# A change to a kernel

A Trainium2 kernel in Tile. Each change is traced through the code before it is run; then its result is given, and at the end why.

## The inputs

From the reference program:

~~~python
D_MODEL = 1024
BATCH = 1
SEQ = 256
DEPTH = 2
HEAD_DIM = 64
N_ATTN_HEADS = 8
N_KV_GROUPS = 2
GQA_RATIO = N_ATTN_HEADS // N_KV_GROUPS
ATTN_WIDTH = N_ATTN_HEADS * HEAD_DIM
N_MLP_GROUPS = 8
MLP_WIDTH = N_MLP_GROUPS * HEAD_DIM
MIX_WIDTH = ATTN_WIDTH + MLP_WIDTH
KV_WIDTH = N_KV_GROUPS * HEAD_DIM
N_BRANCH = 3
GATE_WIDTH = N_ATTN_HEADS * N_BRANCH
IN_SIZES = [ATTN_WIDTH] + [KV_WIDTH] * 6 + [GATE_WIDTH, MLP_WIDTH, MLP_WIDTH]
IN_WIDTH = ATTN_WIDTH + 6 * KV_WIDTH + GATE_WIDTH + 2 * MLP_WIDTH
ROT_DIM = HEAD_DIM // 4
ROPE_THETA = 500000.0
CMP_LEN = 32
CMP_STRIDE = 16
CMP_HIDDEN = 256
SEL_LEN = 64
N_SELECT = 16
WINDOW = 512
Q_BLOCK = 128
CHUNK = 128
D_FF = 2816
CONV_WIDTH = 3
PLE_DIM = 256
NORM_EPS = 1e-6
NEG = -1e30
FORCED = 1e9
kernel_name = "hybrid_nsa_gmlp_convffn_trunk"
_drawn_inputs = setup_inputs
def setup_inputs(seed: int = 0) -> dict:
    key = jax.random.key(seed)
    ks = jax.random.split(key, 32)
    L = DEPTH
    def nrm(k, shape, scale):
        return jax.random.normal(k, shape, dtype=jnp.float32) * scale
    def gain(k, shape):
        return 1.0 + nrm(k, shape, 0.05)
    return {
        "x": nrm(ks[0], (BATCH, SEQ, D_MODEL), 1.0),
        "p": nrm(ks[1], (DEPTH, BATCH, SEQ, PLE_DIM), 1.0),
        "pre_mix_g": gain(ks[2], (L, D_MODEL)),
        "w_in": nrm(ks[3], (L, D_MODEL, IN_WIDTH), D_MODEL ** -0.5),
        "cmp_pe": nrm(ks[4], (L, 2, CMP_LEN, HEAD_DIM), 0.1),
        "cmp_w1": nrm(ks[5], (L, 2, CMP_LEN * HEAD_DIM, CMP_HIDDEN), (CMP_LEN * HEAD_DIM) ** -0.5),
        "cmp_b1": nrm(ks[6], (L, 2, CMP_HIDDEN), 0.02),
        "cmp_w2": nrm(ks[7], (L, 2, CMP_HIDDEN, HEAD_DIM), CMP_HIDDEN ** -0.5),
        "cmp_b2": nrm(ks[8], (L, 2, HEAD_DIM), 0.02),
        "gmlp_ln_g": gain(ks[9], (L, MLP_WIDTH)),
        "gmlp_ln_b": nrm(ks[10], (L, MLP_WIDTH), 0.02),
        "gmlp_ws": nrm(ks[11], (L, N_MLP_GROUPS, CHUNK, CHUNK), 0.5 * CHUNK ** -0.5),
        "gmlp_bs": 1.0 + nrm(ks[12], (L, N_MLP_GROUPS, CHUNK), 0.1),
        "attn_out_g": gain(ks[13], (L, ATTN_WIDTH)),
        "mlp_out_g": gain(ks[14], (L, MLP_WIDTH)),
        "w_o": nrm(ks[15], (L, MIX_WIDTH, D_MODEL), MIX_WIDTH ** -0.5),
        "post_mix_g": gain(ks[16], (L, D_MODEL)),
        "pre_ffn_g": gain(ks[17], (L, D_MODEL)),
        "w_up": nrm(ks[18], (L, D_MODEL, 2 * D_FF), D_MODEL ** -0.5),
        "conv_w": nrm(ks[19], (L, CONV_WIDTH, 2 * D_FF), CONV_WIDTH ** -0.5),
        "conv_b": nrm(ks[20], (L, 2 * D_FF), 0.02),
        "w_down": nrm(ks[21], (L, D_FF, D_MODEL), D_FF ** -0.5),
        "post_ffn_g": gain(ks[22], (L, D_MODEL)),
        "ple_norm_g": gain(ks[23], (L, D_MODEL)),
        "w_ple_gate": nrm(ks[24], (L, D_MODEL, D_MODEL), D_MODEL ** -0.5),
        "w_ple_proj": nrm(ks[25], (L, PLE_DIM, D_MODEL), PLE_DIM ** -0.5),
    }
def setup_inputs(seed=0):
    import zlib
    import numpy as np
    out = dict(_drawn_inputs(seed))
    spreads = {}
    factors = {'cmp_b1': 3.416, 'gmlp_ln_g': 5.071, 'gmlp_ln_b': 23.874, 'ple_norm_g': 7.337}
    for name, (base, spread) in spreads.items():
        noise = np.random.default_rng([zlib.crc32(name.encode()), seed]).standard_normal(out[name].shape)
        drawn = base * np.exp(spread * noise) if base else spread * noise
        out[name] = __import__('jax').numpy.asarray(drawn.astype(out[name].dtype))
    for name, factor in factors.items():
        out[name] = (out[name] * factor).astype(out[name].dtype)
    return out
~~~

## The kernel

This version passes the check below. Parts that the changes do not touch are left out, as marked.

~~~python
from contextlib import ExitStack
import numpy as np
import concourse.bass as bass
import concourse.tile as tile
from concourse import mybir
from concourse._compat import with_exitstack
F32 = mybir.dt.float32
F32R = mybir.dt.float32r
BF = mybir.dt.bfloat16
AF = mybir.ActivationFunctionType
ALU = mybir.AluOpType
P = 128
L = 2
S = 256
D = 1024
NF = 22
EPS = 1e-6
NEG = -1e30
QCOLS = [h * 64 + d for j in range(4) for h in (j, j + 4) for d in range(64)]
HEADS = [h for j in range(4) for h in (j, j + 4)]
GCOLS = [h * 3 + b for b in range(3) for h in HEADS]
C_KV = list(range(512, 768)) + list(range(768, 896)) + list(range(1024, 1152))
C_Q = QCOLS
C_V = list(range(896, 1024)) + list(range(1152, 1280)) + [1280 + c for c in GCOLS]
C_U = list(range(1304, 1816))
C_G = list(range(1816, 2328))
PAR = {}
# ... lines 28 to 31 left out
NPAR = _o
NGAIN = 24
ROW = {}
_o = 0
for _n, _w in (("ln_g", 512), ("ln_b", 512), ("post_mix", 1024), ("pre_ffn", 1024), ("post_ffn", 1024)):
    ROW[_n] = (_o, _w)
    _o += _w
NROW = _o
CST = {}
_o = 0
for _n, _w in (("cos", 32), ("sin", 32), ("ccos", 16), ("csin", 16), ("mask", 256), ("cmask", 32),
               ("cones", 32), ("blk", 8), ("fold", 128), ("ident", 128)):
    CST[_n] = (_o, _w)
    _o += _w
NCST = _o
CHUNKS = []
CHUNKS += [(k, 2048) for k in (("KV", 0), ("KV", 1), ("Q", 0), ("Q", 1), ("G", 0), ("G", 1), ("w1", 0, 0), ("w1", 0, 1),
                               ("U", 0), ("U", 1), ("w1", 1, 0), ("w1", 1, 1))]
CHUNKS += [(("V", 0), 1120), (("V", 1), 1120)]
CHUNKS += [(("wo", i), 2048) for i in (2, 3, 0, 1)]
CHUNKS += [(("proj",), 2048)]
LAG = 7
TAIL = 3
FFN = []
_d = 0
for _f in range(NF):
    FFN.append(("up", _f))
    if _f >= LAG and (_f - LAG) % 2 == 1 and _d < 11 - TAIL:
        FFN.append(("down", _d))
        _d += 1
FFN += [("down", i) for i in range(_d, 11)]
CHUNKS += [(k, 2048) for k in FFN]
CHUNKS += [(("gate", n, i), 2048) for n in range(2) for i in range(2)]
NCH = len(CHUNKS)
CIDX = {c[0]: i for i, c in enumerate(CHUNKS)}
COFF = []
_o = 0
for _l in range(L):
    for _k, _w in CHUNKS:
        COFF.append(_o)
        _o += P * _w
WTOT = _o
HL_BUFS = 5
RAW_BUFS = 3
M_BUFS = 16
G_BUFS = 6
QX = 7
WU = 9
NUP = 0
XA = 3
TK = (0, 0, 0)
AX = (3, 0)
HK = (1, 2, 6, 8, 13)
EL, TL, VL = 1, 2, 3
EV = 4
FL = [1.0] * 20
@with_exitstack
def tile_trunk(ctx: ExitStack, tc: tile.TileContext, x, pT, wst, par, rows, wsT, cst, out):
    nc = tc.nc
    E = ctx.enter_context
    keep = E(tc.tile_pool(name="keep", bufs=1))
    rawp = E(tc.tile_pool(name="rawp", bufs=RAW_BUFS))
    hlp = E(tc.tile_pool(name="hlp", bufs=HL_BUFS))
    parp = E(tc.tile_pool(name="parp", bufs=2))
    mp = E(tc.tile_pool(name="mp", bufs=M_BUFS))
    gp = E(tc.tile_pool(name="gp", bufs=G_BUFS))
    x0p = E(tc.tile_pool(name="x0p", bufs=1))
    kp = E(tc.tile_pool(name="kp", bufs=1))
    x1p = E(tc.tile_pool(name="x1p", bufs=1))
    sm = E(tc.tile_pool(name="sm", bufs=16))
    psp = E(tc.tile_pool(name="psp", bufs=8, space=bass.MemoryType.PSUM))
    E(tc.manual_schedule())
    cnt = [0]
    def nm(s):
        cnt[0] += 1
        return f"{s}_{cnt[0]}"
    def m(cols=512, dt=F32):
        return mp.tile([P, cols], dt, tag="m", name=nm("m"))
    def grow():
        return gp.tile([P, 512], F32, tag="g", name=nm("g"))
    def ps():
        return psp.tile([P, 512], F32, tag="ps", name=nm("ps"))
    def small(c=1):
        return sm.tile([P, c], F32, tag=f"s{c}", name=nm("s"), bufs={1: 16, 2: 16, 6: 2, 8: 6}.get(c, 4 if c < 48 else 2))
    raws, hls = {}, {}
    st = {"dma": 0, "split": 0, "col": 0, "old": 0, "due": 0, "l": 0}
    finished = set()
    pend = []
    NT = L * NCH
    def emit_dma(parts=1):
        i = st["dma"]
        if i >= NT:
            return
        w = CHUNKS[i % NCH][1]
        r = rawp.tile([P, 2048], F32, tag="raw", name=nm("raw"))
        src = wst[COFF[i]:COFF[i] + P * w].rearrange("(p c) -> p c", p=P)
# ... lines 128 to 145 left out
    def split_high():
# ... lines 147 to 149 left out
        if a == 0:
            hls[i] = hlp.tile([P, 2, 2048], F32R, tag="hl", name=nm("hl"))
# ... lines 152 to 156 left out
        if b == w:
            st["col"] = 0
            st["split"] += 1
    def split_low():
        i, a, b, last, g = pend.pop(0)
        r, t = raws[i], hls[i]
        hi = t[:, 0, a:b].bitcast(F32)
        if g is None:
            nc.vector.tensor_tensor(t[:, 1, a:b], r[:, a:b], hi, op=ALU.subtract)
        else:
            nc.vector.scalar_tensor_tensor(t[:, 1, a:b], r[:, a:b], g, hi, op0=ALU.mult, op1=ALU.subtract)
        if last:
            raws.pop(i)
            emit_dma()
    def can_split():
        return st["split"] < NT and st["split"] - st["old"] < HL_BUFS
    def tick():
        st["due"] += 512
        while st["due"] > 0:
            if pend:
                split_low()
            if not can_split():
                st["due"] = 0
                return
            split_high()
            st["due"] -= pend[-1][2] - pend[-1][1]
    def wget(l, key, upto=2048):
        i = l * NCH + CIDX[key]
        while st["split"] < i or st["split"] == i and st["col"] < upto:
            assert can_split(), (key, st)
            split_high()
        while pend and (pend[0][0] < i or pend[0][0] == i and pend[0][1] < upto):
            split_low()
        return hls[i]
    def wdone(l, *keys):
        for key in keys:
            finished.add(l * NCH + CIDX[key])
        while st["old"] in finished:
            hls.pop(st["old"])
            st["old"] += 1
    h = keep.tile([P, 2, D], F32, name="h")
    cs = keep.tile([P, NCST], F32, name="cs")
    pts = {}
    def load_par(l):
        pts[l] = parp.tile([P, NPAR], F32, tag="par", name=nm("par"))
        nc.sync.dma_start(pts[l], par[l])
    def load_row(l, name):
        o, w = ROW[name]
        g = [grow() for _ in range(w // 512)]
        for i, v in enumerate(g):
            nc.sync.dma_start(v, rows[l, o + i * 512:o + (i + 1) * 512].partition_broadcast(P))
        return g
    o, w = CST["ident"]
    pts[0] = parp.tile([P, NPAR], F32, tag="par", name=nm("par"))
    nc.sync.dma_start(cs[:, o:o + w], cst[:, o:o + w])
    start_x = [(t, n) for t in range(2) for n in range(2)]
    raw0 = rawp.tile([P, 2048], F32, tag="raw", name=nm("raw"))
# ... lines 214 to 225 left out
    def C(n):
        o, w = CST[n]
        return cs[:, o:o + w]
    ident = C("ident")
    nhalf = keep.tile([P, 1], F32, name="nhalf")
    nc.vector.memset(nhalf, -0.5)
    junk = keep.tile([P, 512], BF, name="junk")
    sc = keep.tile([P, 2, 128], F32, name="sc")
    def new_x0():
        return x0p.tile([P, 2, 8, S], F32R, tag="x0", name=nm("X0"))
# ... lines 236 to 246 left out
    def rstd_of(ss, n):
# ... lines 248 to 254 left out
        return r
    def xpose(src, X, k0, t):
        b = ps()
        for c in range(4):
            nc.tensor.transpose(b[:, c * P:(c + 1) * P], src[:, c * P:(c + 1) * P], ident)
        bv = b.rearrange("p (k t) -> p k t", k=4)
        hi = X[:, 0, k0:k0 + 4, t * P:(t + 1) * P]
        nc.scalar.activation(hi, bv, AF.Copy)
        nc.vector.tensor_tensor(X[:, 1, k0:k0 + 4, t * P:(t + 1) * P], bv, hi.bitcast(F32), op=ALU.subtract)
# ... lines 264 to 274 left out
    def xpose2(y, X, t):
        for n in range(2):
            xpose(y[n], X, 4 * n, t)
    def hrow(t):
        return [h[:, t, n * 512:(n + 1) * 512] for n in range(2)]
    def post_update(t, banks, gb):
        ss = small(2)
        tmp = [m(), m()]
# ... lines 283 to 301 left out
    def G(n, i=None):
        o, w = PAR[n]
        return pts[st["l"] if i is None else i][:, o:o + w]
    wz = m(512, BF)
    nc.vector.memset(wz, 0.0)
    wb = ps()
    def warm_up(n):
        for _ in range(n):
            nc.tensor.matmul(wb, wz[:, 0:P], wz, start=True, stop=True)
    warm_up(WU)
    rs = [None, None]
    for l in range(L):
        st["l"] = l
        early = x1p.tile([P, 4, 1024], F32, tag="x1", name=nm("early"))
        kT = kp.tile([P, 2, 2, 528], F32R, tag="kt", name=nm("kT"))
        F = early[:, 0].rearrange("p (c t) -> p c t", c=4)
        def win(key, t, done, w=512, hooks={}):
            box = []
            def unit(k):
                if k == 0:
                    box.append(ps())
                c0 = (k % 4) * w
                W = wget(l, (key, k // 4), c0 + w)
                mm3(box[0][:, :w], X0, k, t, (W[:, 0, c0:c0 + w], W[:, 1, c0:c0 + w]), k == 0, k == 7)
                if k % 4 == 3 and t == 1:
                    wdone(l, (key, k // 4))
                if k == 7:
                    done(box.pop())
                if k in hooks:
                    hooks[k]()
            return [(w / 800.0, lambda k=k: unit(k)) for k in range(8)]
        todo = []
        due = [0.0, 0.0]
        def run(units, ticks=True):
            for c, u in units:
                u()
                due[1] += c if ticks else 0.0
                while due[1] >= 0.64:
                    due[1] -= 0.64
                    tick()
        def fill(c):
            due[0] += c
            while todo and due[0] > 0:
                due[0] -= todo[0][0]
                run([todo.pop(0)])
            due[0] = min(due[0], 0.0)
        def drain():
            fill(1e6)
            due[0] = 0.0
        def d4(z):
            return z.rearrange("p (n s d) -> p n s d", n=8, s=2)
        def heads_evac(z, t, o, n0):
            v = d4(z)
            nc.scalar.activation(v[:, :, 0, :], o.rearrange("p (n d) -> p n d", n=8), AF.Copy, scale=rs[t])
            rope(v[:, n0:, 0, :], 8 - n0, C("cos")[:, t * 16:(t + 1) * 16], C("sin")[:, t * 16:(t + 1) * 16])
            nc.vector.tensor_copy(v[:, :, 1, :], v[:, :, 0, :])
        def k_trans(t, z):
            b = ps()
            for c in range(4):
                trans(b[:, c * P:(c + 1) * P], z[:, c * P:(c + 1) * P])
            b2 = ps()
            for gi in range(2):
                for i, br in enumerate((0, 1) if t == 0 else (1, 0)):
                    c = 4 + br * 2 + gi
                    trans(b2[:, (gi * 2 + i) * P:(gi * 2 + i + 1) * P], z[:, c * P:(c + 1) * P])
            bv = b.rearrange("p (c t) -> p c t", c=4)
            nc.scalar.activation(F[0:64, :, t * P:(t + 1) * P], bv[0:64], AF.Copy)
            if t == 0:
                nc.scalar.activation(F[64:128, :, 0:127], bv[64:128, :, 1:128], AF.Copy)
            else:
                nc.scalar.activation(F[64:128, :, 127:255], bv[64:128], AF.Copy)
            o0 = 256 if t == 0 else 0
            b2v = b2.rearrange("p (g c) -> p g c", g=2)
            hi = kT[:, 0, :, o0:o0 + 256]
            nc.scalar.activation(hi, b2v, AF.Copy)
            nc.vector.tensor_tensor(kT[:, 1, :, o0:o0 + 256], b2v, hi.bitcast(F32), op=ALU.subtract)
        q2 = [None, None]
        def q_trans(t, z):
            q2[t] = [m(512, F32R), m(512, F32R)]
            bs = [ps(), ps()]
            for i in range(8):
                trans(bs[i // 4][:, (i % 4) * P:(i % 4 + 1) * P], z[:, i * P:(i + 1) * P])
            for half in range(2):
                qv = q2[t][half]
                nc.scalar.activation(qv, bs[half], AF.Copy)
                nc.vector.tensor_tensor(qv[64:128], bs[half][64:128], qv[64:128].bitcast(F32), op=ALU.subtract)
        zkv = [early[:, 1], early[:, 2]]
        zq = early[:, 3]
        kv = [win("KV", t, lambda o, t=t: heads_evac(zkv[t], t, o, 4)) for t in range(2)]
        if l == 0:
            def first(t, n):
                xpose(hrow(t)[n], X0, 4 * n, t)
            first(0, 0)
            first(0, 1)
            run(kv[0][0:2])
            first(1, 0)
            run(kv[1][0:2])
            run(kv[0][2:3] + kv[1][2:3])
            first(1, 1)
            run(kv[0][3:4] + kv[1][3:4])
            rs[0] = norm_stat(0)
            run(kv[0][4:5] + kv[1][4:5])
            rs[1] = norm_stat(1)
            for k in range(5, 8):
                run(kv[0][k:k + 1] + kv[1][k:k + 1])
        else:
            run(kv[0][:QX])
            xpose2(hrow(1), X0, 1)
            run(kv[0][QX:])
        ln = load_row(l, "ln_g") + load_row(l, "ln_b")
        ws = load_ws(l)
        if l == 0:
            run(win("Q", 0, lambda o: heads_evac(zq, 0, o, 0), hooks={2: lambda: k_trans(0, zkv[0]),
                                                                      5: lambda: k_trans(1, zkv[1])}))
        else:
            run(kv[1][:6])
            k_trans(0, zkv[0])
            run(kv[1][6:])
            run(win("Q", 0, lambda o: heads_evac(zq, 0, o, 0), hooks={5: lambda: k_trans(1, zkv[1])}))
        vn = [m(), m()]
        ug = [None, None]
        def gmlp_v(t, o):
            v = m()
            nc.scalar.activation(v, o, AF.Gelu_apprx_tanh, scale=rs[t])
            return v
        def gmlp_ln(t, v):
            bst = small(6)
            nc.vector.bn_stats(bst, v)
            mv = small(2)
            nc.vector.bn_aggr(mv, bst)
            ve = small()
            nc.vector.tensor_scalar(ve, mv[:, 1:2], EPS, None, op0=ALU.add)
            r = small()
            nc.gpsimd.tensor_tensor(r, ve, nhalf, op=ALU.pow)
            nc.vector.tensor_scalar(v, v, mv[:, 0:1], r, op0=ALU.subtract, op1=ALU.mult)
            nc.vector.tensor_tensor(v, v, ln[0], op=ALU.mult)
            for i in range(2):
                nc.vector.tensor_tensor(
                    vn[i].rearrange("p (g c d) -> p g c d", g=4, c=2)[:, :, t, :],
                    v[:, i * 256:(i + 1) * 256].rearrange("p (g d) -> p g d", g=4),
                    ln[1][:, i * 256:(i + 1) * 256].rearrange("p (g d) -> p g d", g=4), op=ALU.add)
        def gmlp_u(t, o):
            ug[t] = m()
            nc.scalar.activation(ug[t], o, AF.Gelu_apprx_tanh, scale=rs[t])
        Xc = [None, None]
        def cmp_x(kv):
            xf = m()
            pe = G("pe")[:, kv * 16:(kv + 1) * 16]
            Xc[kv] = [m(512, F32R), m(512, F32R)]
            xv = xf.rearrange("p (e g n) -> p e g n", e=16, g=2)
            nc.gpsimd.memset(xv[:, :, :, 15:16], 0.0)
            for half in range(2):
                src = F[:, 2 * kv:2 * kv + 2, 16 * half:16 * half + 240].rearrange(
                    "p g (n e two) -> p e g n two", e=8, two=2)[:, :, :, :, 0]
                pv = pe[:, half * 8:(half + 1) * 8].unsqueeze(2).unsqueeze(3).to_broadcast([P, 8, 2, 15])
                nc.vector.tensor_tensor(xv[:, half * 8:(half + 1) * 8, :, 0:15], src, pv, op=ALU.add)
            for half in range(2):
                v = Xc[kv][half].rearrange("p (e s c) -> p e s c", e=8, s=2)
                sv = xf[:, half * 256:(half + 1) * 256].rearrange("p (e c) -> p e c", e=8)
                nc.scalar.activation(v[:, :, 0, :], sv, AF.Copy)
                nc.vector.tensor_tensor(v[:, :, 1, :], sv, v[:, :, 0, :].bitcast(F32), op=ALU.subtract)
        yc = [None, None]
        def cmp_w1(kv):
            box = []
            def unit(j):
                if j == 0:
                    box.append(ps())
                o = box[0]
                for i in range(4 * j, 4 * j + 4):
                    W = wget(l, ("w1", kv, i // 8), (i % 8) * 256 + 256)
                    xs = Xc[kv][i // 8][:, (i % 8) * 64:(i % 8) * 64 + 64]
                    for s in range(2):
                        nc.tensor.matmul(o[0:64, 0:256], xs, W[:, s, (i % 8) * 256:(i % 8) * 256 + 256],
                                         start=(i == 0 and s == 0), stop=(i == 15 and s == 1))
                if j % 2 == 1:
                    wdone(l, ("w1", kv, j // 2))
                if j == 3:
                    yc[kv] = m()
                    nc.scalar.activation(yc[kv][0:64, 0:256], o[0:64, 0:256], AF.Copy)
                    box.pop()
            return [(0.86, lambda j=j: unit(j)) for j in range(4)]
        def cmp_hid(kv, y):
            o = ps()
            n = 32 if kv == 0 else 128
            hh = m()
            for c in range(2):
                nc.tensor.matmul(o[:, c * P:c * P + n], y[0:64, c * P:(c + 1) * P], C("fold")[0:64, 0:n],
                                 start=True, stop=True)
            for c in range(2):
                nc.scalar.activation(hh[:, c * P:c * P + n], o[:, c * P:c * P + n], AF.Gelu_apprx_tanh,
                                     bias=G("b1")[:, kv * 2 + c:kv * 2 + c + 1])
            return hh
        zv = [None, None]
        gates = small(48)
        def gate_of(t):
            return gates[:, t * 24:(t + 1) * 24]
        def v_evac(t, o):
            zv[t] = m()
            nc.scalar.activation(zv[t][:, 0:280], o[:, 0:280], AF.Copy, scale=rs[t])
            nc.scalar.activation(gate_of(t), zv[t][:, 256:280], AF.Tanh, scale=0.5)
            nc.gpsimd.tensor_scalar(gate_of(t), gate_of(t), 0.5, 0.5, op0=ALU.mult, op1=ALU.add)
        active = []
        def advance():
            for g in list(active):
                if next(g, 0) == 0:
                    active.remove(g)
        def advance_last():
            next(active[-1])
        def finish():
            while active:
                advance()
        def half_stat(src):
            ss = small(2)
            square_mean(src, ss[:, 0:1])
            r = rstd_of(ss, 1)
            yield 1
            nc.vector.tensor_scalar(src, src, r, None, op0=ALU.mult)
        scr = [None]
        A = [dict(sums=small(16)) for _ in range(2)]
        def att_S(t, hp):
            gi = hp % 2
            at = A[t]
            qq = q2[t][hp // 4][:, (hp % 4) * P:(hp % 4 + 1) * P]
            b = ps()
            if t == 0:
                sp = m()
                sx, p = sp[:, 0:256], sp[:, 256:512]
            else:
                if hp == 0:
                    scr[0] = x0p.tile([P, 8, 512], F32, tag="x0", name=nm("scr"))
                sx, p = scr[0][:, hp % 2], scr[0][:, 2 + hp % 3]
            mn = small(2)
            c0 = 256 if t == 0 else 0
            for i in range(2):
                nc.tensor.matmul(b[:, c0:512], qq, kT[:, i, gi, c0:512], start=(i == 0), stop=(i == 1))
            if t == 0:
                srcs = [b[:, 256:384], b[:, 384:512]]
                dst = [sx[:, 0:128], sx[:, 128:256]]
                msk = C("mask")[:, 0:128]
            else:
                win1 = b[:, 0:128]
                srcs = [b[:, 128:384].rearrange("p (b c) -> p b c", b=2),
                        bass.AP(tensor=win1.tensor, offset=win1.offset,
                                ap=[list(win1.ap[0]), [384, 2], [1, 128]])]
                dst = [sx[:, i * 256:(i + 1) * 256].rearrange("p (b c) -> p b c", b=2) for i in range(2)]
                msk = C("mask").rearrange("p (b c) -> p b c", b=2)
            for i in range(2):
                nc.vector.tensor_tensor_reduce(dst[i], srcs[i], msk, -0.125, 3e38, ALU.add, ALU.min,
                                               mn[:, i:i + 1])
            at["s", hp] = sx, mn, p
        def att_E(t, hp):
            at = A[t]
            sx, mn, p = at.pop(("s", hp))
            n = 128 if t == 0 else 256
            for i in range(2):
                nc.scalar.activation(p[:, i * n:(i + 1) * n], sx[:, i * n:(i + 1) * n], AF.Exp, scale=-1.0,
                                     bias=mn[:, i:i + 1], accum_out=at["sums"][:, i * 8 + hp:i * 8 + hp + 1])
            at["p", hp] = p
        def att_T(t, hp):
            at = A[t]
            p = at.pop(("p", hp))
            nb = 2 if t == 0 else 4
            b = ps()
            for i in range(nb):
                nc.tensor.transpose(b[:, i * P:(i + 1) * P], p[:, i * P:(i + 1) * P], ident)
            pT_ = m() if t == 0 else scr[0][:, 5 + hp % 2]
            if t == 0 or hp % 4 < EV:
                nc.scalar.activation(pT_[:, 0:nb * P], b[:, 0:nb * P], AF.Copy)
            else:
                nc.vector.tensor_copy(pT_[:, 0:nb * P], b[:, 0:nb * P])
            at["pt", hp] = pT_
        def att_V(t, hp):
            at = A[t]
            gi = hp % 2
            if hp % 4 == 0:
                at["ob"] = ps()
            ob = at["ob"]
            pT_ = at.pop(("pt", hp))
            for br in range(2):
                o = ob[:, br * 256 + (hp % 4) * 64:br * 256 + (hp % 4) * 64 + 64]
                c0 = br * 128 + gi * 64
                if t == 0:
                    nc.tensor.matmul(o, pT_[:, br * P:(br + 1) * P], zv[0][:, c0:c0 + 64], start=True, stop=True)
                else:
                    for i, kt in enumerate((1, 0)):
                        nc.tensor.matmul(o, pT_[:, (br * 2 + i) * P:(br * 2 + i + 1) * P], zv[kt][:, c0:c0 + 64],
                                         start=(i == 0), stop=(i == 1))
        def att_O(t, q0):
            at = A[t]
            ob = at.pop("ob")
            yield 1
            if q0 == 0:
                at["ao"] = m()
            cf = small(8)
            cv = cf.rearrange("p (b n) -> p b n", b=2)
            sums = at["sums"].rearrange("p (b n) -> p b n", b=2)[:, :, q0:q0 + 4]
            nc.vector.reciprocal(cv, sums)
            gt = gate_of(t).rearrange("p (b n) -> p b n", b=3)[:, 1:3, q0:q0 + 4]
            nc.vector.tensor_tensor(cv, cv, gt, op=ALU.mult)
            tmp = m() if t == 0 else scr[0][:, 7]
            nc.vector.tensor_tensor(tmp.rearrange("p (n d) -> p n d", n=8), ob.rearrange("p (n d) -> p n d", n=8),
                                    cf.unsqueeze(2).to_broadcast([P, 8, 64]), op=ALU.mult)
            nc.vector.tensor_tensor(at["ao"][:, q0 * 64:q0 * 64 + 256], tmp[:, 0:256], tmp[:, 256:512], op=ALU.add)
        def att_C(t):
            at = A[t]
            b = ps()
            for hp in range(8):
                qq = q2[t][hp // 4][:, (hp % 4) * P:(hp % 4 + 1) * P]
                nc.tensor.matmul(b[:, hp * 32:(hp + 1) * 32].rearrange("p (i n) -> p i n", i=2), qq,
                                 kT[:, :, hp % 2, 512:528], start=True, stop=True)
            sv = sc[:, t].rearrange("p (h n) -> p h n", h=8)
            bv = b[:, 0:256].rearrange("p (h i n) -> p h i n", h=8, i=2)
            nc.vector.tensor_tensor(sv, bv[:, :, 0], C("cmask")[:, t * 16:(t + 1) * 16].unsqueeze(1).to_broadcast(
                [P, 8, 16]), op=ALU.add)
            nc.vector.tensor_tensor(sv, sv, bv[:, :, 1], op=ALU.add)
        def att_cmp(t):
            at = A[t]
            s3 = sc[:, t].rearrange("p (h n) -> p h n", h=8)
            mx = small(8)
            nc.vector.tensor_reduce(mx, s3, axis=mybir.AxisListType.X, op=ALU.max)
            nc.vector.tensor_tensor(s3, s3, mx.unsqueeze(2).to_broadcast([P, 8, 16]), op=ALU.subtract)
            yield 1
            nc.scalar.activation(sc[:, t], sc[:, t], AF.Exp, scale=0.125)
            yield 1
            on = C("cones")[:, t * 16:(t + 1) * 16].unsqueeze(1).to_broadcast([P, 8, 16])
            nc.vector.tensor_tensor(s3, s3, on, op=ALU.mult)
            s8 = small(8)
            nc.vector.tensor_reduce(s8, s3, axis=mybir.AxisListType.X, op=ALU.add)
            nc.vector.tensor_scalar(s8, s8, 1e-30, None, op0=ALU.max)
            c8 = small(8)
            nc.vector.reciprocal(c8, s8)
            nc.vector.tensor_tensor(c8, c8, gate_of(t)[:, 0:8], op=ALU.mult)
            nc.vector.tensor_tensor(s3, s3, c8.unsqueeze(2).to_broadcast([P, 8, 16]), op=ALU.mult)
            yield 1
            b = ps()
            nc.tensor.transpose(b[:, 0:P], sc[:, t], ident)
            at["pc"] = m()
            nc.vector.tensor_copy(at["pc"][:, 0:P], b[:, 0:P])
        def att_out(t):
            at = A[t]
            oc = ps()
            nc.tensor.matmul(oc, at["pc"][:, 0:P], vbd[0], start=True, stop=True)
            nc.vector.tensor_tensor(at["ao"], at["ao"], oc, op=ALU.add)
            yield 1
            yield from half_stat(at["ao"])
            yield 1
            xpose(at.pop("ao"), X1, 0, t)
            at.clear()
        mixo = {}
        def wo_unit(t, k, n):
            if t not in mixo:
                mixo[t] = [ps(), ps()]
            c0 = (k % 2) * 1024 + n * 512
            W = wget(l, ("wo", k // 2), c0 + 512)
            mm3(mixo[t][n], X1, k, t, (W[:, 0, c0:c0 + 512], W[:, 1, c0:c0 + 512]), k == 4, k == 3)
        def steps(hooks, early_s):
            seq = [(t, hp) for t in range(2) for hp in range(8)]
            for i in range(16 + VL):
                if early_s <= i < 16:
                    att_S(*seq[i])
                if 0 <= i - EL < 16:
                    att_E(*seq[i - EL])
                if 0 <= i - TL < 16:
                    att_T(*seq[i - TL])
                advance()
                if i in hooks:
                    hooks[i]()
                fill(FL[i])
                if 0 <= i - VL < 16:
                    t, hp = seq[i - VL]
                    att_V(t, hp)
                    if hp % 4 == 3:
                        active.append(att_O(t, hp - 3))
                        advance_last()
        kc = [None]
        def cmp_k(hid):
            kc[0] = m()
            v = kc[0]
            oc = ps()
            for c in range(2):
                nc.tensor.matmul(oc[0:32, 0:64], hid[:, c * P:c * P + 32], G("w2")[:, c * 64:(c + 1) * 64],
                                 start=(c == 0), stop=(c == 1))
            nc.vector.tensor_tensor(v[0:32, 0:64], oc[0:32, 0:64], G("b2")[0:32, 0:64], op=ALU.add)
            rope(v[0:32, 0:64].rearrange("p (n d) -> p n d", n=1), 1, C("ccos")[0:32], C("csin")[0:32], p=32)
            nc.vector.tensor_copy(v[0:32, 64:128], v[0:32, 0:64])
        def cmp_kT():
            oc = ps()
            trans(oc[:, 0:32], kc[0][0:32, 0:128])
            ocv = oc[:, 0:32].rearrange("p (g n) -> p g n", g=2)
            nc.scalar.activation(kT[:, 0, :, 512:528], ocv, AF.Copy)
            nc.vector.tensor_tensor(kT[:, 1, :, 512:528], ocv, kT[:, 0, :, 512:528].bitcast(F32), op=ALU.subtract)
        vbd = [None]
        def cmp_v(hid):
            oc = ps()
            for c in range(2):
                nc.tensor.matmul(oc[:, 0:64], hid[:, c * P:(c + 1) * P], G("w2")[:, 128 + c * 64:128 + (c + 1) * 64],
                                 start=(c == 0), stop=(c == 1))
            vc = m()
            nc.vector.tensor_tensor(vc[:, 0:64], oc[:, 0:64], G("b2")[:, 64:128], op=ALU.add)
            vbd[0] = m()
            nc.vector.tensor_tensor(vbd[0].rearrange("p (b d) -> p b d", b=8),
                                    vc[:, 0:64].unsqueeze(1).to_broadcast([P, 8, 64]),
                                    C("blk").unsqueeze(2).to_broadcast([P, 8, 64]), op=ALU.mult)
        gv = [None, None]
        hid = [None, None]
        def put(d, i, v):
            d[i] = v
        run(win("Q", 1, lambda o: heads_evac(zq, 1, o, 0), hooks={3: lambda: q_trans(0, zq)}))
        run(win("G", 0, lambda o: put(gv, 0, gmlp_v(0, o)), hooks={3: lambda: q_trans(1, zq)}))
        run(win("G", 1, lambda o: put(gv, 1, gmlp_v(1, o)), hooks={1: lambda: cmp_x(0)}))
        run(cmp_w1(0))
        run(win("U", 0, lambda o: gmlp_u(0, o),
                hooks={0: lambda: cmp_x(1), 1: lambda: put(hid, 0, cmp_hid(0, yc[0])), 3: lambda: gmlp_ln(0, gv[0]),
                       5: lambda: cmp_k(hid[0]), 6: lambda: gmlp_ln(1, gv[1])}))
        run(cmp_w1(1))
        run(win("U", 1, lambda o: gmlp_u(1, o),
                hooks={0: lambda: cmp_kT(), 1: lambda: put(hid, 1, cmp_hid(1, yc[1])), 3: lambda: att_C(0),
                       4: lambda: cmp_v(hid[1]), 5: lambda: (att_C(1), att_S(0, 0)), 6: lambda: att_S(0, 1)}))
        mixb = [None, None]
        def mixing():
            for i in range(2):
                mixb[i] = ps()
                for gg in range(4):
                    nc.tensor.matmul(mixb[i][:, gg * P:(gg + 1) * P], ws[i][:, gg * P:(gg + 1) * P],
                                     vn[i][:, gg * P:(gg + 1) * P], start=True, stop=True)
        def mixed(t):
            for i in range(2):
                ov = mixb[i].rearrange("p (g c d) -> p g c d", g=4, c=2)
                bs = G("bs")[:, i * 4:(i + 1) * 4].unsqueeze(2).to_broadcast([P, 4, 64])
                dst = mlp[t][:, i * 256:(i + 1) * 256].rearrange("p (g d) -> p g d", g=4)
                mx = m()[:, 0:256].rearrange("p (g d) -> p g d", g=4)
                nc.vector.tensor_tensor(mx, ov[:, :, t, :], bs, op=ALU.add)
                nc.vector.tensor_tensor(dst, mx, dst, op=ALU.mult)
            yield 1
            yield from half_stat(mlp[t])
            yield 1
            if t == 1:
                gpost.extend(load_row(l, "post_mix"))
                gffn.extend(load_row(l, "pre_ffn"))
            xpose(mlp[t], X1, 4, t)
            todo.extend(w_o(t, 4))
        pp = {}
        ppt = []
        pf = grow()
        nc.sync.dma_start(pf, pT[l])
        ph, pl = m(512, F32R), m(512, F32R)
        def p_split():
            nc.scalar.activation(ph, pf, AF.Copy)
            nc.vector.tensor_tensor(pl, pf, ph.bitcast(F32), op=ALU.subtract)
        def proj(t, n):
            W = wget(l, ("proj",))
            o = ps()
            for k in range(2):
                xh = ph[:, k * 256 + t * P:k * 256 + (t + 1) * P]
                xl = pl[:, k * 256 + t * P:k * 256 + (t + 1) * P]
                c0 = k * 1024 + n * 512
# ... lines 758 to 761 left out
            if not ppt:
                ppt.append(kp.tile([P, 4, 512], F32, tag="kt", name=nm("pp")))
            pp[t, n] = ppt[0][:, t * 2 + n]
            nc.scalar.activation(pp[t, n], o, AF.Copy, scale=0.5)
            if (t, n) == (1, 1):
                wdone(l, ("proj",))
        mlp = ug
        X1 = x1p.tile([P, 2, 8, S], F32R, tag="x1", name=nm("X1"))
        todo += win("V", 0, lambda o: v_evac(0, o), 280)
        todo += win("V", 1, lambda o: v_evac(1, o), 280)
        def w_o(t, k0, outer=False, hooks={}):
            def unit(k, n):
                wo_unit(t, k, n)
                if t == 1 and k % 2 == 1 and n == 1:
                    wdone(l, ("wo", k // 2))
                if (k, n) in hooks:
                    hooks[k, n]()
            kn = [(k, n) for k in range(k0, k0 + 4) for n in range(2)]
            if outer:
                kn.sort(key=lambda v: v[1])
            return [(0.64, lambda k=k, n=n: unit(k, n)) for k, n in kn]
        gpost, gffn = [], []
        steps({0: mixing, HK[0]: lambda: active.append(mixed(0)), HK[1]: lambda: active.append(mixed(1)),
               HK[2]: lambda: active.append(att_cmp(0)), HK[3]: lambda: active.append(att_cmp(1)),
               HK[4]: lambda: active.append(att_out(0))}, 2)
        finish()
        p_split()
        active.append(att_out(1))
        for _ in range(3):
            advance()
        drain()
        def mix_update(t):
            post_update(t, mixo[t], gpost)
            r = norm_stat(t)
            y = [m(), m()]
            for n in range(2):
                nc.vector.scalar_tensor_tensor(y[n], h[:, t, n * 512:(n + 1) * 512], r, gffn[n],
                                               op0=ALU.mult, op1=ALU.mult)
            return y
        run(w_o(0, 0, hooks={AX: advance}), TK[0])
        ya = mix_update(0)
        X0 = new_x0()
        run(w_o(1, 0, True, hooks={(XA, 1): lambda: xpose2(ya, X0, 0)}), TK[1])
        yb = mix_update(1)
        for t in range(2):
            for n in range(2):
                proj(t, n)
                if TK[2]:
                    tick()
                    tick()
        gT = {}
        cw = G("conv_w")
        cb = G("conv_b")
        def up_mm(f, o, t0, t1):
            W = wget(l, ("up", f))
            for s in range(2):
                ov = o[:, s * 256 + t0 * P:s * 256 + t1 * P]
                for k in range(8):
                    c0 = k * 256 + s * 128
                    hi, lo = W[:, 0, c0:c0 + 128], W[:, 1, c0:c0 + 128]
                    xh, xl = X0[:, 0, k, t0 * P:t1 * P], X0[:, 1, k, t0 * P:t1 * P]
                    nc.tensor.matmul(ov, hi, xh, start=(k == 0), stop=False)
                    nc.tensor.matmul(ov, hi, xl, start=False, stop=False)
                    nc.tensor.matmul(ov, lo, xh, start=False, stop=(k == 7))
                    if k % 2 == 1 and (t1 - t0 == 2 or k % 4 == 3):
                        tick()
            if t1 == 2:
                wdone(l, ("up", f))
        def up(f, o=None):
            if o is None:
                o = ps()
                up_mm(f, o, 0, 2)
            c = m()
            for s in range(2):
                ci = s * NF + f
                nc.scalar.activation(c[:, s * 256:(s + 1) * 256], o[:, s * 256:(s + 1) * 256], AF.Identity,
                                     bias=cb[:, ci:ci + 1], scale=cw[:, 88 + ci:88 + ci + 1])
            for s in range(2):
                ci = s * NF + f
                cv = c[:, s * 256:(s + 1) * 256]
                ov = o[:, s * 256:(s + 1) * 256]
                nc.vector.scalar_tensor_tensor(cv[:, 1:256], ov[:, 0:255], cw[:, 44 + ci:45 + ci], cv[:, 1:256],
                                               op0=ALU.mult, op1=ALU.add)
                nc.vector.scalar_tensor_tensor(cv[:, 2:256], ov[:, 0:254], cw[:, ci:ci + 1], cv[:, 2:256],
                                               op0=ALU.mult, op1=ALU.add)
                if s == 0:
                    sl = m()
                    nc.scalar.activation(sl[:, 0:256], cv, AF.Silu)
            nc.vector.tensor_tensor(c[:, 256:512], c[:, 256:512], sl[:, 0:256], op=ALU.mult)
            gt = m(512, F32R)
            nc.scalar.activation(gt[:, 0:256], c[:, 256:512], AF.Copy)
            nc.vector.tensor_tensor(gt[:, 256:512], c[:, 256:512], gt[:, 0:256].bitcast(F32), op=ALU.subtract)
            gT[f] = gt
        fo = [[ps(), ps()] for _ in range(2)]
        def down_unit(f, t, n):
            W = wget(l, ("down", f // 2))
            xh = gT[f][:, t * P:(t + 1) * P]
            xl = gT[f][:, 256 + t * P:256 + (t + 1) * P]
            c0 = (f % 2) * 1024 + n * 512
            hi, lo = W[:, 0, c0:c0 + 512], W[:, 1, c0:c0 + 512]
            nc.tensor.matmul(fo[t][n], xh, hi, start=(f == 0), stop=False)
            nc.tensor.matmul(fo[t][n], xh, lo, start=False, stop=False)
            nc.tensor.matmul(fo[t][n], xl, hi, start=False, stop=(f == NF - 1))
        T0 = 11 - TAIL
        uo = [ps() for _ in range(NUP)]
        for f in range(NUP):
            up_mm(f, uo[f], 0, 1)
        xpose2(yb, X0, 1)
        for f in range(NUP):
            up_mm(f, uo[f], 1, 2)
            up(f, uo[f])
        for kind, i in FFN:
            if kind == "up":
                if i >= NUP:
                    up(i)
                if i == NF - 6:
                    gpost = load_row(l, "post_ffn")
                    if l + 1 < L:
                        load_par(l + 1)
            elif i < T0:
                for t in range(2):
# ... lines 883 to 903 left out
        def gate(t, n, hooks={}):
            o = ps()
            for c in range(2):
                W = wget(l, ("gate", n, c))
# ... lines 908 to 924 left out
        gate(0, 1, hooks={3: lambda: xpose2(hrow(1), X1, 1)})
# ... lines 926 to 928 left out
        gate(1, 1, hooks={1: lambda: xpose2(hrow(0), X0, 0)} if l + 1 < L else {})
# ... lines 930 to 936 left out
def _constants():
    c = np.zeros((P, NCST), np.float32)
    def put(n, a):
        o, w = CST[n]
        c[:a.shape[0], o:o + w] = a
# ... lines 942 to 985 left out
def _layout(inputs):
# ... lines 987 to 992 left out
    par = np.zeros((L, P, NPAR), np.float32)
    def put(l, n, v):
        o, w = PAR[n]
        par[l, :, o:o + w] = v
# ... lines 997 to 1012 left out
def kernel(**inputs):
# ... lines 1014 to 1017 left out
    for name, a in _layout(inputs).items():
        arrays[f"in_{name}_dram"] = a
        args.append(nc.dram_tensor(f"in_{name}_dram", a.shape, mybir.dt.from_np(a.dtype), kind="ExternalInput").ap())
    args.append(nc.dram_tensor("out_0_dram", (S, D), F32, kind="ExternalOutput").ap())
# ... lines 1022 to 1026 left out
~~~

## The check

Each version is built for the chip and then run in the instruction-level simulator with its race detector on. The run must end, and the outputs must be finite and agree with the reference within bounds. A version can fail by a data race, a semaphore race, a deadlock, NaN or inf, wrong values, a read of memory that it has not written, or a refusal by the build. The simulator fills memory that was never written with NaN and refuses most reads of bytes that still belong to an earlier tile. Tile gives a tile its slot at its first write; tiles of one tag take their slots in the order in which the code first writes them, while other ready work may be reordered; a deadlock over slots is found when the kernel is built.

## Change 1, to the kernel above

~~~diff
--- before.py
+++ after.py
@@ -45,9 +45,9 @@
     _o += _w
 NCST = _o
 CHUNKS = []
-CHUNKS += [(k, 2048) for k in (("KV", 0), ("KV", 1), ("Q", 0), ("Q", 1), ("G", 0), ("G", 1), ("w1", 0, 0), ("w1", 0, 1),
-                               ("U", 0), ("U", 1), ("w1", 1, 0), ("w1", 1, 1))]
+CHUNKS += [(k, 2048) for k in (("KV", 0), ("KV", 1), ("Q", 0), ("Q", 1))]
 CHUNKS += [(("V", 0), 1120), (("V", 1), 1120)]
+CHUNKS += [(k, 2048) for k in (("w1", 0, 0), ("w1", 0, 1), ("G", 0), ("G", 1), ("w1", 1, 0), ("w1", 1, 1), ("U", 0), ("U", 1))]
 CHUNKS += [(("wo", i), 2048) for i in (2, 3, 0, 1)]
 CHUNKS += [(("proj",), 2048)]
 LAG = 7
@@ -76,15 +76,16 @@
 M_BUFS = 16
 G_BUFS = 6
 QX = 7
+TQ = [512, 450, 512, 650]
 WU = 9
-NUP = 0
 XA = 3
 TK = (0, 0, 0)
 AX = (3, 0)
-HK = (1, 2, 6, 8, 13)
 EL, TL, VL = 1, 2, 3
 EV = 4
-FL = [1.0] * 20
+FA = [2.8] * 11
+FB = [1.5] * 11
+HB = (1, 2, 3)
 @with_exitstack
 def tile_trunk(ctx: ExitStack, tc: tile.TileContext, x, pT, wst, par, rows, wsT, cst, out):
     nc = tc.nc
@@ -114,7 +115,7 @@
     def small(c=1):
         return sm.tile([P, c], F32, tag=f"s{c}", name=nm("s"), bufs={1: 16, 2: 16, 6: 2, 8: 6}.get(c, 4 if c < 48 else 2))
     raws, hls = {}, {}
-    st = {"dma": 0, "split": 0, "col": 0, "old": 0, "due": 0, "l": 0}
+    st = {"dma": 0, "split": 0, "col": 0, "old": 0, "due": 0, "l": 0, "ph": 0}
     finished = set()
     pend = []
     NT = L * NCH
@@ -171,7 +172,7 @@
     def can_split():
         return st["split"] < NT and st["split"] - st["old"] < HL_BUFS
     def tick():
-        st["due"] += 512
+        st["due"] += TQ[st["ph"]]
         while st["due"] > 0:
             if pend:
                 split_low()
@@ -312,6 +313,7 @@
     rs = [None, None]
     for l in range(L):
         st["l"] = l
+        st["ph"] = 0
         early = x1p.tile([P, 4, 1024], F32, tag="x1", name=nm("early"))
         kT = kp.tile([P, 2, 2, 528], F32R, tag="kt", name=nm("kT"))
         F = early[:, 0].rearrange("p (c t) -> p c t", c=4)
@@ -392,6 +394,8 @@
             def first(t, n):
                 xpose(hrow(t)[n], X0, 4 * n, t)
             first(0, 0)
+            split_high()
+            split_low()
             first(0, 1)
             run(kv[0][0:2])
             first(1, 0)
@@ -418,6 +422,10 @@
             k_trans(0, zkv[0])
             run(kv[1][6:])
             run(win("Q", 0, lambda o: heads_evac(zq, 0, o, 0), hooks={5: lambda: k_trans(1, zkv[1])}))
+        gv = [None, None]
+        hid = [None, None]
+        def put(d, i, v):
+            d[i] = v
         vn = [m(), m()]
         ug = [None, None]
         def gmlp_v(t, o):
@@ -461,7 +469,7 @@
                 nc.scalar.activation(v[:, :, 0, :], sv, AF.Copy)
                 nc.vector.tensor_tensor(v[:, :, 1, :], sv, v[:, :, 0, :].bitcast(F32), op=ALU.subtract)
         yc = [None, None]
-        def cmp_w1(kv):
+        def cmp_w1(kv, hooks={}):
             box = []
             def unit(j):
                 if j == 0:
@@ -479,6 +487,8 @@
                     yc[kv] = m()
                     nc.scalar.activation(yc[kv][0:64, 0:256], o[0:64, 0:256], AF.Copy)
                     box.pop()
+                if j in hooks:
+                    hooks[j]()
             return [(0.86, lambda j=j: unit(j)) for j in range(4)]
         def cmp_hid(kv, y):
             o = ps()
@@ -518,14 +528,15 @@
             nc.vector.tensor_scalar(src, src, r, None, op0=ALU.mult)
         scr = [None]
         A = [dict(sums=small(16)) for _ in range(2)]
+        def s0(i, w=256):
+            return early[:, 1:4].rearrange("p a c -> p (a c)")[:, i * 256:i * 256 + w]
         def att_S(t, hp):
             gi = hp % 2
             at = A[t]
             qq = q2[t][hp // 4][:, (hp % 4) * P:(hp % 4 + 1) * P]
             b = ps()
             if t == 0:
-                sp = m()
-                sx, p = sp[:, 0:256], sp[:, 256:512]
+                sx, p = s0(hp % 2), s0(2 + hp % 3)
             else:
                 if hp == 0:
                     scr[0] = x0p.tile([P, 8, 512], F32, tag="x0", name=nm("scr"))
@@ -564,11 +575,8 @@
             b = ps()
             for i in range(nb):
                 nc.tensor.transpose(b[:, i * P:(i + 1) * P], p[:, i * P:(i + 1) * P], ident)
-            pT_ = m() if t == 0 else scr[0][:, 5 + hp % 2]
-            if t == 0 or hp % 4 < EV:
-                nc.scalar.activation(pT_[:, 0:nb * P], b[:, 0:nb * P], AF.Copy)
-            else:
-                nc.vector.tensor_copy(pT_[:, 0:nb * P], b[:, 0:nb * P])
+            pT_ = s0(5 + hp % 2) if t == 0 else scr[0][:, 5 + hp % 2]
+            nc.scalar.activation(pT_[:, 0:nb * P], b[:, 0:nb * P], AF.Copy)
             at["pt", hp] = pT_
         def att_V(t, hp):
             at = A[t]
@@ -598,7 +606,7 @@
             nc.vector.reciprocal(cv, sums)
             gt = gate_of(t).rearrange("p (b n) -> p b n", b=3)[:, 1:3, q0:q0 + 4]
             nc.vector.tensor_tensor(cv, cv, gt, op=ALU.mult)
-            tmp = m() if t == 0 else scr[0][:, 7]
+            tmp = s0(8, 512) if t == 0 else scr[0][:, 7]
             nc.vector.tensor_tensor(tmp.rearrange("p (n d) -> p n d", n=8), ob.rearrange("p (n d) -> p n d", n=8),
                                     cf.unsqueeze(2).to_broadcast([P, 8, 64]), op=ALU.mult)
             nc.vector.tensor_tensor(at["ao"][:, q0 * 64:q0 * 64 + 256], tmp[:, 0:256], tmp[:, 256:512], op=ALU.add)
@@ -654,21 +662,20 @@
             c0 = (k % 2) * 1024 + n * 512
             W = wget(l, ("wo", k // 2), c0 + 512)
             mm3(mixo[t][n], X1, k, t, (W[:, 0, c0:c0 + 512], W[:, 1, c0:c0 + 512]), k == 4, k == 3)
-        def steps(hooks, early_s):
-            seq = [(t, hp) for t in range(2) for hp in range(8)]
-            for i in range(16 + VL):
-                if early_s <= i < 16:
-                    att_S(*seq[i])
-                if 0 <= i - EL < 16:
-                    att_E(*seq[i - EL])
-                if 0 <= i - TL < 16:
-                    att_T(*seq[i - TL])
+        def steps(t, fl, hooks):
+            for i in range(8 + VL):
+                if i < 8:
+                    att_S(t, i)
+                if 0 <= i - EL < 8:
+                    att_E(t, i - EL)
+                if 0 <= i - TL < 8:
+                    att_T(t, i - TL)
                 advance()
                 if i in hooks:
                     hooks[i]()
-                fill(FL[i])
-                if 0 <= i - VL < 16:
-                    t, hp = seq[i - VL]
+                fill(fl[i])
+                if 0 <= i - VL < 8:
+                    hp = i - VL
                     att_V(t, hp)
                     if hp % 4 == 3:
                         active.append(att_O(t, hp - 3))
@@ -706,17 +713,6 @@
         hid = [None, None]
         def put(d, i, v):
             d[i] = v
-        run(win("Q", 1, lambda o: heads_evac(zq, 1, o, 0), hooks={3: lambda: q_trans(0, zq)}))
-        run(win("G", 0, lambda o: put(gv, 0, gmlp_v(0, o)), hooks={3: lambda: q_trans(1, zq)}))
-        run(win("G", 1, lambda o: put(gv, 1, gmlp_v(1, o)), hooks={1: lambda: cmp_x(0)}))
-        run(cmp_w1(0))
-        run(win("U", 0, lambda o: gmlp_u(0, o),
-                hooks={0: lambda: cmp_x(1), 1: lambda: put(hid, 0, cmp_hid(0, yc[0])), 3: lambda: gmlp_ln(0, gv[0]),
-                       5: lambda: cmp_k(hid[0]), 6: lambda: gmlp_ln(1, gv[1])}))
-        run(cmp_w1(1))
-        run(win("U", 1, lambda o: gmlp_u(1, o),
-                hooks={0: lambda: cmp_kT(), 1: lambda: put(hid, 1, cmp_hid(1, yc[1])), 3: lambda: att_C(0),
-                       4: lambda: cmp_v(hid[1]), 5: lambda: (att_C(1), att_S(0, 0)), 6: lambda: att_S(0, 1)}))
         mixb = [None, None]
         def mixing():
             for i in range(2):
@@ -735,11 +731,6 @@
             yield 1
             yield from half_stat(mlp[t])
             yield 1
-            if t == 1:
-                gpost.extend(load_row(l, "post_mix"))
-                gffn.extend(load_row(l, "pre_ffn"))
-            xpose(mlp[t], X1, 4, t)
-            todo.extend(w_o(t, 4))
         pp = {}
         ppt = []
         pf = grow()
@@ -766,9 +757,6 @@
             if (t, n) == (1, 1):
                 wdone(l, ("proj",))
         mlp = ug
-        X1 = x1p.tile([P, 2, 8, S], F32R, tag="x1", name=nm("X1"))
-        todo += win("V", 0, lambda o: v_evac(0, o), 280)
-        todo += win("V", 1, lambda o: v_evac(1, o), 280)
         def w_o(t, k0, outer=False, hooks={}):
             def unit(k, n):
                 wo_unit(t, k, n)
@@ -780,12 +768,38 @@
             if outer:
                 kn.sort(key=lambda v: v[1])
             return [(0.64, lambda k=k, n=n: unit(k, n)) for k, n in kn]
-        gpost, gffn = [], []
-        steps({0: mixing, HK[0]: lambda: active.append(mixed(0)), HK[1]: lambda: active.append(mixed(1)),
-               HK[2]: lambda: active.append(att_cmp(0)), HK[3]: lambda: active.append(att_cmp(1)),
-               HK[4]: lambda: active.append(att_out(0))}, 2)
+        st["ph"] = 1
+        run(win("Q", 1, lambda o: heads_evac(zq, 1, o, 0), hooks={3: lambda: q_trans(0, zq)}))
+        todo += win("V", 0, lambda o: v_evac(0, o), 280, hooks={3: lambda: q_trans(1, zq)})
+        todo += win("V", 1, lambda o: v_evac(1, o), 280, hooks={2: lambda: cmp_x(0)})
+        todo += cmp_w1(0)
+        todo += win("G", 0, lambda o: put(gv, 0, gmlp_v(0, o)),
+                    hooks={1: lambda: put(hid, 0, cmp_hid(0, yc[0])), 5: lambda: cmp_k(hid[0])})
+        todo += win("G", 1, lambda o: put(gv, 1, gmlp_v(1, o)),
+                    hooks={0: lambda: cmp_kT(), 2: lambda: cmp_x(1), 4: lambda: gmlp_ln(0, gv[0])})
+        todo += cmp_w1(1, hooks={0: lambda: att_C(0), 2: lambda: att_C(1)})
+        todo += win("U", 0, lambda o: gmlp_u(0, o),
+                    hooks={0: lambda: gmlp_ln(1, gv[1]), 1: lambda: put(hid, 1, cmp_hid(1, yc[1])),
+                           2: lambda: active.append(att_cmp(0)), 4: lambda: cmp_v(hid[1]), 6: mixing})
+        todo += win("U", 1, lambda o: gmlp_u(1, o), hooks={1: lambda: active.append(mixed(0)),
+                                                           4: lambda: active.append(att_cmp(1))})
+        steps(0, FA, {})
+        drain()
         finish()
+        st["ph"] = 2
+        X1 = x1p.tile([P, 2, 8, S], F32R, tag="x1", name=nm("X1"))
+        active.append(mixed(1))
         p_split()
+        gpost = load_row(l, "post_mix")
+        gffn = load_row(l, "pre_ffn")
+        def wo_fill(t):
+            xpose(mlp[t], X1, 4, t)
+            todo.extend(w_o(t, 4))
+        def att_0():
+            yield from att_out(0)
+            todo.extend(w_o(0, 0))
+        steps(1, FB, {HB[0]: lambda: wo_fill(0), HB[1]: lambda: active.append(att_0()), HB[2]: lambda: wo_fill(1)})
+        finish()
         active.append(att_out(1))
         for _ in range(3):
             advance()
@@ -798,7 +812,6 @@
                 nc.vector.scalar_tensor_tensor(y[n], h[:, t, n * 512:(n + 1) * 512], r, gffn[n],
                                                op0=ALU.mult, op1=ALU.mult)
             return y
-        run(w_o(0, 0, hooks={AX: advance}), TK[0])
         ya = mix_update(0)
         X0 = new_x0()
         run(w_o(1, 0, True, hooks={(XA, 1): lambda: xpose2(ya, X0, 0)}), TK[1])
@@ -809,6 +822,7 @@
                 if TK[2]:
                     tick()
                     tick()
+        st["ph"] = 3
         gT = {}
         cw = G("conv_w")
         cb = G("conv_b")
@@ -863,17 +877,10 @@
             nc.tensor.matmul(fo[t][n], xh, lo, start=False, stop=False)
             nc.tensor.matmul(fo[t][n], xl, hi, start=False, stop=(f == NF - 1))
         T0 = 11 - TAIL
-        uo = [ps() for _ in range(NUP)]
-        for f in range(NUP):
-            up_mm(f, uo[f], 0, 1)
         xpose2(yb, X0, 1)
-        for f in range(NUP):
-            up_mm(f, uo[f], 1, 2)
-            up(f, uo[f])
         for kind, i in FFN:
             if kind == "up":
-                if i >= NUP:
-                    up(i)
+                up(i)
                 if i == NF - 6:
                     gpost = load_row(l, "post_ffn")
                     if l + 1 < L:
~~~

### Trace

1. The hunks in order.
- CHUNKS: the V, w1, G and U chunks are reordered; this moves `CIDX`, `COFF` and the order of the `raw` and `hl` tiles.
- Constants: `TQ`, `FA`, `FB` and `HB` arrive; `NUP`, `HK` and `FL` go.
- `st["ph"]` selects the step added by `tick`; four places set it.
- Start of layer 0: one `split_high()` and one `split_low()` between `first(0, 0)` and `first(0, 1)`.
- `gv`, `hid` and `put` are defined earlier as well.
- `cmp_w1` takes hooks.
- `s0` views `early[:, 1:4]` (tag `x1`). For t = 0, `sx`, `p`, `pT_` and `tmp` come from it instead of tag `m`.
- `att_T` always evacuates with ScalarE.
- `steps` handles one t per call, with 11 trips.
- The `run(...)` block of Q 1, G, w1 and U goes; most of it becomes `todo` units.
- `mixed` loses its row loads, `xpose` and `todo.extend`.
- `X1` (tag `x1`, one slot) is created after the first `steps`, `drain` and `finish`.
- `wo_fill` and `att_0` are new; `steps(1, ...)` is followed by `finish()`.
- `run(w_o(0, 0, hooks={AX: advance}), TK[0])` is removed.
- The `NUP` loops go.

2. Chunk order against use. Uses now run KV, Q (t = 0, then t = 1), V, w1 0, G, w1 1, U, wo 2, 3, 0, 1, proj. The list reads KV, Q, V, w1 0, G, w1 1, U, wo 2, 3, 0, 1, proj. `wget` asserts `can_split()`, that is `split - old < 5`. Each pair is retired by `if k % 4 == 3 and t == 1`, by `if j % 2 == 1` or, for wo, by `if t == 1 and k % 2 == 1 and n == 1` before the next pair is needed. At most two chunks are held by uses, so the assert holds. V is 1120 wide and `c0 + w` reaches 3*280+280 = 1120, inside the chunk.

3. The early split. Does `split_high()` find a raw tile? The lines that issue the first loads are left out, as is part of `split_high`. The old code reached the same call through `wget` in `run(kv[0][0:2])`, with only `first(0, 1)` in between, and `first` is just an `xpose` that issues no DMA. `pend` gains one entry and loses one.

4. `s0` against the old contents of `early`. Flat columns 0..1023 are `zkv[0]`, 1024..2047 are `zkv[1]`, and 2048..3071 are `zq`. `sx` takes blocks 0 and 1, `p` 2 to 4, `pT_` 5 and 6, and `tmp` 2048..2559. Both `k_trans` calls precede `steps(0)`. Is `zq` still needed when `tmp` is written? `q_trans(1, zq)` is the hook of V 0 at k = 3, reached by the fill of trip 0 (2.8 covers eight units of 0.35). The first `att_O(0, 0)` is made at trip 6 and writes `tmp` at trip 7. The read comes first in the code.

5. Reuse inside `s0`. Trip i runs S(i), E(i-1), T(i-2), V(i-3). `sx` of hp is read by E at trip hp+1 and rewritten by S at trip hp+2. `p` is written at hp+1, read at hp+2 and next written at hp+4. `pT_` is written at hp+2, read at hp+3 and rewritten at hp+4. No value is lost.

6. First `todo` trips. Fill totals are 2.8, 5.6, 8.4 and so on up to 30.8; the queue is 5.6 + 3.44 + 5.12 + 5.12 + 3.44 + 5.12 + 5.12 = 32.96. `zv[0]` exists after V 0 at trip 0 or 1; `att_V(0, 0)` wants it at trip 3. `yc[0]` comes from w1 0 at j = 3, before `cmp_hid` in G 0 at k = 1. `cmp_kT` (G 1, k = 0) precedes `att_C(0)` (w1 1, j = 0). Both `gmlp_ln` calls precede `mixing` (U 0, k = 6). `mixed(0)` is appended in U 1 at k = 1, after `gmlp_u(0)` set `ug[0]`; `mlp = ug` is the same list. `drain()` and `finish()` complete the rest.

7. The repeated `gv = [None, None]` after the functions. All `todo` units are created and run after that rebinding, and the closures read the current name, so they see one list.

8. Single-slot pools. `scr` takes tag `x0` at `att_S(1, 0)`; the last reader of `X0`, U 1, was drained earlier. `X1` takes tag `x1` after `finish()` ran the last `att_O(0, 4)`, the last user of `early`. `new_x0()` follows the second `finish()`, which ends `att_O(1, 4)`. `pp` takes tag `kt` after `att_S(1, 7)`. Every release lies earlier in the code than the next first write.

9. Tag `m` in `steps(1)`: `q2[1]` 2, `zv` 2, `ao` 2, `vbd` 1, `pc` 2, `ug` 2, `ph` and `pl` 2, total 13, plus a temporary in `mixed(1)`: 14 of 16. PSUM: `mixo` 4, `ob` 1, and the S, T, `oc` and `xpose` banks one at a time; `mixb` is let go by the first advance at trip 0. That stays under 8. Tag `g`: `ln` is released by the `gmlp_ln` calls and `ws` by `mixing`; `pf`, `gpost` and `gffn` need 5 of 6. The size of `load_ws` is not printed.

10. Writers of `X1` and their times. `mixed(1)` gets its third advance (the scaling) at trip 2 of `steps(1)`, and `wo_fill(1)` runs at trip 3, after it. `wo_fill(0)` at trip 1 and `wo_fill(1)` at trip 3 write k 4..7 for t = 0 and 1. `att_0` is appended at trip 2 and advanced at trips 3, 4, 5 and 6; on the fourth it runs `xpose(at.pop("ao"), X1, 0, t)` for t = 0 and then queues `w_o(0, 0)`. Three of the four quarters of `X1` have writers.

11. Who writes k 0..3 for t = 1? Ahead of `run(w_o(1, 0, True, ...))`, only `att_out(1)`. The driver is
`active.append(att_out(1))`, `for _ in range(3): advance()`, `drain()`.
Advance 1 runs the matmul and the add to the first `yield 1`. Advance 2 enters `half_stat` and stops at its `yield 1` after `rstd_of`. Advance 3 scales `src`, leaves `half_stat` and stops at the second outer `yield 1`. The `xpose` needs advance 4.

12. Where could advance 4 come from? Before the change it was `hooks={AX: advance}` with `AX = (3, 0)`, inside the removed `run(w_o(0, 0, ...))`. The new `w_o(0, 0)` is queued in `att_0` without hooks. `drain()` only calls `fill(1e6)`, and `fill` runs units without `advance`. The new `finish()` stands before the append. `mix_update(0)` calls `post_update` and `norm_stat`, whose bodies are partly left out; nothing printed has them drive `active`. `run(w_o(1, 0, True, ...))` has one hook, `xpose2(ya, X0, 0)`, which fills `X0`. The next layer then binds `active = []`, so the generator is dropped.

13. The consumer: `w_o(1, 0, True)` runs `wo_unit(1, k, n)` for k = 0..3, and `mm3(mixo[t][n], X1, k, t, ...)` takes tokens 128..255 of `X1` at those k. Those bytes were never written under the name `X1`; its slot last held `early`, whose F, z and `s0` data lay there. `mm3` is left out, yet its arguments name exactly that part. This occurs in layer 0 on every schedule.

14. Remaining changes: `TQ` only changes how far splitting runs ahead, still bounded by `can_split()`. Dropping the `NUP` loops changes nothing, as `NUP` was 0.

15. Weighing. Order, slots, banks and the weight queue close. The lost fourth advance of `att_out(1)` is certain and leads to TensorE reading a quarter of `X1` that has no writer ahead of that read. The forecast is a refused read of unwritten or earlier-tile bytes in layer 0, ahead of any value comparison.

Verdict before the run: it reads memory that it has not written, or goes out of bounds (chance of passing: 3 in 100).

### Result

The version read memory that it had not written, or went out of bounds.

~~~text
RuntimeError: Attempt to read data for sbuf tensor X1_178_1065 (id: 134) accessed memory that's potentially conflicting with
  - early_8_130 (line 317, id: 17)
~~~

## Trying a fix

Steps 11 to 13 found this. `X1_178_1065` (id 134) is the X1 whose k 0..3, t = 1 quarter has no writer ahead of `w_o(1, 0, True)`; `early_8_130` (line 317, id 17) is the slot's former tile. The repair must supply the fourth advance after `drain()`, before `w_o(1, 0, True)`.

~~~diff
--- before.py
+++ after.py
@@ -805,4 +805,5 @@
             advance()
         drain()
+        finish()
         def mix_update(t):
             post_update(t, mixo[t], gpost)
~~~

`finish()` resumes `att_out(1)` at its `xpose`, which writes the missing quarter of `X1` before `w_o(1, 0, True)` reads it. The generator queues no units, so nothing is left in `todo`. The `xpose` needs one PSUM bank beside the four of `mixo`, and `ao` is released afterwards. No tile that stays held across its waits keeps that bank from it. The remaining risk is a value or race fault in the reordered schedule that the refused read hid. Chance of passing: 89 in 100.

The patched version passed the check.

The pass confirms that the missing fourth advance was the only fault the check met. The patch cures it: `finish()` after `drain()` finds only `att_out(1)` in `active` and resumes it through its `xpose`. It takes back no part of the change and adds no wait beyond the one that the data needs. The advance did not have to come after `drain()`, as the text before the run said: four advances before `drain()` would also write the quarter in time. The patched version was not run on a chip.

## Why change 1 failed

The deciding rule is that the simulator refuses most reads of a tile's bytes, a matmul's here among them, until a write under that tile's own name, even where its slot holds older data. It comes from the check's description. Before the change, `hooks={AX: advance}` in the removed `run(w_o(0, 0, ...))` supplied the write. A chip would meet the fault too: the transpose is never issued, so the matmuls would take leftovers of `early` and give wrong sums (not run).

The trace in hindsight. Steps 11 to 13 decided it, and they hold. Step 3 rests partly on left-out lines of `split_high` and on those that issue the first loads, step 9 on the unprinted `load_ws`, step 12 on `post_update` and `norm_stat`, and step 13 on `mm3`. The pass of the patched version settles the doubts about `s0` reuse, slots, banks and weight order as far as the check goes.

To carry over. When a change removes a call that carried a hook advancing a generator, count the yields ahead of the generator's write, and see that at least one more advance than that is left between its append and the first reader of what it writes; a drain of another queue does not count.
